# Hybrid attention block: three attention branches, gates, and output projection

A Trainium2 kernel in Tile, and a series of changes to it. Each change is traced through the code, then its result is given.

The kernel splits activations and weights into high and low F32R parts and forms each projection from three products per tile. `Stream.run` walks units of two 128-row K tiles (one for kind `mem`), issues 24 matmuls per token unit into four PSUM banks, and calls `tick()` after every third matmul. Each tick advances `clock` by half a slot and runs the deferred closures that `later` and `at_slot` put on a heap, so normalisation, constants and attention heads are interleaved with the matmuls. `manual_schedule` covers PE, DVE, Activation and Pool, so each of these engines issues its instructions in the order in which the closures issue them; that order is also the one in which reads and writes are recorded and synchronised. Attention follows from `Chain` objects that take counted resources, and a later phase computes gates, branch outputs and the final product.

## The inputs

The reference program's inputs, by name, type and shape:

~~~text
x: float32 [1, 512, 2048]
mem: float32 [1, 256, 2048]
norm_gain: float32 [1, 2048]
mem_norm_gain: float32 [1, 2048]
w_in: float32 [1, 2048, 12300]
b_forget: float32 [1, 12]
q_gain_a: float32 [1, 64]
k_gain_a: float32 [1, 64]
sinks_a: float32 [1, 12]
q_gain_b: float32 [1, 64]
k_gain_b: float32 [1, 64]
q_gain_c: float32 [1, 128]
k_gain_c: float32 [1, 128]
w_mem_kv: float32 [1, 2048, 1024]
w_branch_a: float32 [1, 768, 2048]
w_branch_b: float32 [1, 768, 2048]
w_branch_c: float32 [1, 512, 2048]
w_out: float32 [1, 2048, 2048]
~~~

## The kernel

This version passes the check below. Parts that the changes do not touch are left out, as marked.

~~~python
import heapq
import itertools
from contextlib import ExitStack
import numpy as np
import concourse.bass as bass
import concourse.tile as tile
from concourse import mybir
from concourse._compat import with_exitstack
from concourse.masks import make_identity
F32 = mybir.dt.float32
F32R = mybir.dt.float32r
AF = mybir.ActivationFunctionType
ALU = mybir.AluOpType
AX = mybir.AxisListType
PSUM = bass.MemoryType.PSUM
P = 128
D = 2048
S = 512
M = 256
KT = D // P
NT = S // P
EPS = 1e-6
NEG = -1e30
QA, KA, VA, ZA = 0, 768, 1024, 1280
QB, KB, VB, ZB, FB = 2048, 2816, 3584, 4352, 5120
QC, ZC, GATE = 5132, 5644, 6156
UK = 2
BOFF = (0, 512, 1024, 896)
BASES_B = ((15, 24, 35.5, 46, 54, 70.5), (15, 24, 34.5, 47, 58, 71.5))
BASES_A = (12, 19, 23.5, 37.5, 43, 48.5, 52, 69.5, 73.5, 78.5, 83, 89)
BASES_C = (10, 18, 26, 34)
STEPS_B = (-11, -8, -4, -2, 0, 1, 1.5, 2.5, 3, 5, 12, 12.5, 14, 15.5)
STEPS_A = (-6, -5, 0, -1.5, 6.5, 8, 11)
STEPS_C = (-7, -5, 0.5, 1, 6.5, 8, 11)
@with_exitstack
def tile_hybrid_block(ctx, tc, xT, x, memT, mem, ng, mng, w_in, b_forget, gqa, gka, sinks, gqb, gkb, gqc, gkc,
                      w_mem, w_a, w_b, w_c, w_out, relm, out):
    nc = tc.nc
    ve, ac, po, pe, sy = nc.vector, nc.scalar, nc.gpsimd, nc.tensor, nc.sync
    cp = ctx.enter_context(tc.tile_pool(name="cp", bufs=1))
    yp = ctx.enter_context(tc.tile_pool(name="yp", bufs=1))
    wp = ctx.enter_context(tc.tile_pool(name="wp", bufs=2))
    psp = tc.tile_pool(name="ps", bufs=1, space=PSUM)
    ps = psp.__enter__()
    def f32(ap):
        return ap.bitcast(F32)
    cp.tile([P, 96], F32, name="lead")
    ident = cp.tile([P, P], F32, name="ident")
    make_identity(nc, ident)
    ah = [cp.tile([P, UK, S], F32R, name=f"ah{i}", tag=f"ah{i}") for i in range(KT // UK)]
    al = [cp.tile([P, UK, S], F32R, name=f"al{i}", tag=f"al{i}") for i in range(KT // UK)]
    def place(n, name, dtype=F32):
        return yp.tile([P, 2, S], dtype, tag=f"ys{n}", name=name)
    ys = {}
    def ysv(br, i):
        if (br, i // 2) not in ys:
            ys[br, i // 2] = place({"B": 0, "A": 3, "C": 6}[br] + i // 2, f"ys{br}{i // 2}")
        return ys[br, i // 2][:, i % 2, :]
    rstdb = cp.tile([P, S], F32, name="rstdb")
    relt = cp.tile([P, 256], F32, name="relt")
    ngt = cp.tile([P, KT], F32, name="ngt")
    mngt = cp.tile([P, KT], F32, name="mngt")
    ac.dma_start(out=ngt, in_=ng)
    gains = {}
    mhalf = cp.tile([P, 8], F32, name="mhalf")
    po.memset(mhalf, -0.5)
    ac.activation(relt[:, :8], mhalf, AF.Exp)
    def late_constants():
        def gain(name, g, d):
            t = cp.tile([P, 1], F32, name=f"g_{name}")
            for o in range(0, P, d):
                sy.dma_start(out=t[o:o + d, :], in_=g)
            if name[0] == "q":
                t2 = cp.tile([P, 1], F32, name=f"gs_{name}")
                later(8, lambda t=t, t2=t2: ve.tensor_scalar(t2, t, float(np.float32(d) ** np.float32(-0.5)), None, op0=ALU.mult))
                t = t2
            gains[name] = t
        steps = [lambda: sy.dma_start(out=bfor, in_=b_forget.partition_broadcast(P))]
        steps += [lambda a=a: gain(*a) for a in (("qb", gqb, 64), ("kb", gkb, 64))]
        steps += [lambda: sy.dma_start(out=nsink, in_=sinks.partition_broadcast(P)),
                  lambda: sy.dma_start(out=relt, in_=relm), lambda: sy.dma_start(out=mngt, in_=mng),
                  lambda: po.tensor_scalar(nsink, nsink, -1.0, None, op0=ALU.mult)]
        steps += [lambda a=a: gain(*a) for a in (("qa", gqa, 64), ("ka", gka, 64), ("qc", gqc, 128), ("kc", gkc, 128))]
        for i, f in enumerate(steps):
            later(3 * i, f)
    nsink = cp.tile([P, 12], F32, name="nsink")
    bfor = cp.tile([P, 12], F32, name="bfor")
    rstds = cp.tile([P, 16], F32, name="rstds")
    rstd, rstd2, mrstd = rstds[:, 0:NT], rstds[:, NT:2 * NT], rstds[:, 2 * NT:2 * NT + 2]
    cq = cp.tile([P, NT, 12], F32, name="cq")
    cdram = nc.dram_tensor("c_rows", (12, S), F32, kind="Internal").ap()
    ysd = {n: nc.dram_tensor(f"ys_{n}", (k * P, S), F32, kind="Internal").ap() for n, k in (("A", 6), ("B", 6), ("C", 4))}
    gdr = [nc.dram_tensor(f"gates_{i}", (S, D), F32, kind="Internal").ap() for i in range(3)]
    yad = nc.dram_tensor("y_alpha", (D // 2, 1024), F32, kind="Internal").ap()
    cnt = [0]
    agenda, seq = [], itertools.count()
    clock = [0.0]
    def at_slot(t, f):
        heapq.heappush(agenda, (t, next(seq), f))
    def later(dt, f):
        at_slot(clock[0] + dt, f)
    def tick():
        clock[0] += 0.5
        while agenda and agenda[0][0] <= clock[0]:
            heapq.heappop(agenda)[2]()
        for c in list(chains):
            c.advance()
    def flush():
        assert not chains
        while agenda:
            heapq.heappop(agenda)[2]()
    chains, chain_end = [], [0.0]
    free = {"T": 2, "P": 2, "PT": 1, "Q": 3, "KH": 3, "KL": 2, "bias": 2, "cb": 2}
    def release(*names):
        for n in names:
            free[n] += 1
    class Chain:
        def __init__(self, base, steps):
            self.base = base
            self.steps = list(steps)
            chains.append(self)
        def advance(self):
            while self.steps and self.base + self.steps[0][0] <= clock[0]:
                o, takes, f = self.steps[0]
                if any(free[n] < takes.count(n) for n in takes):
                    self.base = clock[0] + 0.5 - o
                    return
                for n in takes:
                    free[n] -= 1
                self.steps.pop(0)
                f()
            if not self.steps:
                chains.remove(self)
                chain_end[0] = clock[0]
    def w_tile(which, dtype=F32R):
        return wp.tile([P, 2, 512], dtype, tag=f"w{which}", name=f"w{which}{cnt[0]}")
# ... lines 137 to 154 left out
            def low(i=i, hi=hi, lo=lo):
                ve.tensor_sub(lo[:, :n], raw[:, i, :n], f32(hi[:, :n]))
# ... lines 157 to 162 left out
    def psum_pj(name):
        return ps.tile([P, 512], F32, tag="pj", bufs=4, name=name)
    class Stream:
# ... lines 166 to 170 left out
        def add(self, name, segs, kind, act, nkt, evac, pre=None):
            banks = {}
            nu = nkt if kind == "mem" else nkt // UK
            for u in range(nu):
                self.units.append((name, segs, kind, act, evac, pre, u, nu, banks))
        def fetch(self, i):
            while self.fetched <= min(i, len(self.units) - 1):
                name, segs, kind, act, evac, pre, u, nu, banks = self.units[self.fetched]
                self.raw[self.fetched] = weights(u * P if kind == "mem" else u * UK * P, segs, kind != "mem")
                self.fetched += 1
        def load(self, i):
            while self.next_load <= min(i, len(self.units) - 1):
                j = self.next_load
                name, segs, kind, act, evac, pre, u, nu, banks = self.units[j]
                if pre is not None and kind != "mem":
                    pre(u)
                if j == 0:
                    self.loaded[j] = first_unit(segs)
                    self.fetched = 1
                else:
                    self.fetch(j)
                    self.loaded[j] = w_split(*self.raw.pop(j))
                    if kind == "mem":
                        pre(u)
                self.next_load += 1
        def run(self, i):
            self.load(i + 1)
            if i >= 8:
                self.fetch(i + 2)
            name, segs, kind, act, evac, pre, u, nu, banks = self.units[i]
            ws = self.loaded.pop(i)
            xh, xl = act(u)
            last = u == nu - 1
            if kind == "mem":
                work = [(2 * c + t, c, 0, t) for c in range(2) for t in range(2)]
            elif last:
                work = [(b, k, k, b) for b in range(4) for k in range(UK)]
            else:
                work = [(b, k, k, b) for k in range(UK) for b in range(4)]
            todo = {}
            for b, w, k, t in work:
                todo[b] = todo.get(b, 0) + 3
                if u == 0 and b not in banks:
                    banks[b] = psum_pj(f"{name}_{b}")
            fresh = set(banks) if u == 0 else set()
            seqs = []
            for b, w, k, t in work:
                hi, lo, n = ws[w]
                c = slice(t * P, (t + 1) * P)
                if kind == "chan":
                    pb = banks[b]
                    ops = [(hi[:, c], xh[:, k, :]), (hi[:, c], xl[:, k, :]), (lo[:, c], xh[:, k, :])]
                else:
                    pb = banks[b][:, :n]
                    ops = [(xh[:, k, c], hi[:, :n]), (xh[:, k, c], lo[:, :n]), (xl[:, k, c], hi[:, :n])]
                seqs.append([(b, pb, a, m) for a, m in ops])
            if i == 0:
                seqs = [[q[o] for q in seqs[4 * k:4 * k + 4]] for k in range(UK) for o in range(3)]
            done = 0
            for ops in seqs:
                for b, pb, a, m in ops:
                    todo[b] -= 1
                    pe.matmul(pb, a, m, start=b in fresh, stop=last and not todo[b])
                    fresh.discard(b)
                    done += 1
                    if last and not todo[b]:
                        evac(b, banks[b])
                    if done % 3 == 0:
                        tick()
    st = Stream()
    def act_x(u):
        return ah[u], al[u]
    tok = tc.tile_pool(name="tok", bufs=1)
    tokp = tok.__enter__()
    early = tc.tile_pool(name="early", bufs=1)
    earlyp = early.__enter__()
    def x_part(u, t, k):
        g = ngt[:, u * UK + k:u * UK + k + 1]
        ac.activation(ah[u][:, k, :], t[:, k, :], AF.Copy, scale=g)
        return lambda: ve.scalar_tensor_tensor(out=al[u][:, k, :], in0=t[:, k, :], scalar=g, in1=f32(ah[u][:, k, :]),
                                               op0=ALU.mult, op1=ALU.subtract)
    def first_unit(segs):
        (w, c0, n), = segs
        raw, h, l = w_tile("a", F32), w_tile("b"), w_tile("c")
        t = earlyp.tile([P, UK, S], F32, tag="xraw", bufs=3, name="xraw0")
        res = []
        for k in range(UK):
            sy.dma_start(out=t[:, k, :], in_=xT[k * P:(k + 1) * P, :])
            sy.dma_start(out=raw[:, k, :n], in_=w[k * P:(k + 1) * P, c0:c0 + n])
        for k in range(UK):
            hi, lo = h[:, k, :], l[:, k, :]
            low = x_part(0, t, k)
            ve.tensor_copy(hi[:, :n], raw[:, k, :n])
            ve.tensor_sub(lo[:, :n], raw[:, k, :n], f32(hi[:, :n]))
            low()
            res.append((hi, lo, n))
        return res
    def load_x(u):
        if u == 0:
            return
        t = earlyp.tile([P, UK, S], F32, tag="xraw", bufs=3, name=f"xraw{u}")
        sy.dma_start(out=t, in_=xT[u * UK * P:(u + 1) * UK * P, :].rearrange("(k p) n -> p k n", p=P))
        for k in range(UK):
            x_part(u, t, k)()
    def square_sums(src, t, c, ss):
        r = earlyp.tile([P, 1024], F32, tag="xtok", bufs=4, name=f"xt{t}{c}")
        sy.dma_start(out=r, in_=src[t * P:(t + 1) * P, c * 1024:(c + 1) * 1024])
        later(6, lambda: ac.activation(r, r, AF.Square, accum_out=ss[:, t, c:c + 1]))
    def root(ss, out_ap, n):
        v = earlyp.tile([P, n], F32, name=f"v_{n}")
        ve.tensor_tensor(v, ss[:, :, 0], ss[:, :, 1], op=ALU.add)
        ve.tensor_scalar(v, v, 1.0 / D, EPS, op0=ALU.mult, op1=ALU.add)
        power(out_ap, v, n)
    def x_norm(t0):
        ss = earlyp.tile([P, NT, 2], F32, name="ss_x")
        for n in range(2 * NT):
            at_slot(t0 + 3 * n, lambda n=n: square_sums(x, n // 2, n % 2, ss))
        at_slot(t0 + 6 * NT + 5, lambda: root(ss, rstd, NT))
        at_slot(t0 + 6 * NT + 7, lambda: ve.scalar_tensor_tensor(out=rstd2, in0=rstd, scalar=1.0 / 64, in1=rstd, op0=ALU.mult,
                                                                 op1=ALU.mult))
    def x_rows():
        bb = earlyp.tile([P, NT, P], F32, name="rstd_cols")
        ve.tensor_copy(bb, rstd.unsqueeze(2).to_broadcast([P, NT, P]))
        rb = sbank("rstd_rows")
        for t in range(NT):
            pe.matmul(rb[:, t * P:(t + 1) * P], bb[:, t, :], ident, start=(t == 0), stop=(t == NT - 1))
        ve.tensor_copy(rstdb, rb)
    def power(out_ap, v, n):
        po.tensor_tensor(out_ap, v, mhalf[:, :n], op=ALU.pow)
    def mem_norm(t0):
        ss = earlyp.tile([P, 2, 2], F32, name="ss_m")
        for k in range(4):
            at_slot(t0 + 4 * k, lambda k=k: square_sums(mem, k // 2, k % 2, ss))
        at_slot(t0 + 24, lambda: root(ss, mrstd, 2))
    def qk_tile(name, tag, n, bufs):
        return tokp.tile([P, NT, n], F32, tag=tag, bufs=bufs, name=name)
    def normalise(t, nh, hd, name, wait, bare=None):
        n = nh * hd
        r = cp.tile([P, 3, 8], F32, tag="nr", bufs=4, name=f"nr_{name}")
        ss, v, rs = (r[:, i, :nh] for i in range(3))
        tv = t.rearrange("p (h d) -> p h d", d=hd)
        def square():
            j = tokp.tile([P, 512], F32, tag="sc", bufs=2, name=f"sq_{name}")
            ac.activation(j[:, :n], t, AF.Square)
            later(1, lambda: mean(j))
        def mean(j):
            ve.tensor_reduce(ss, j[:, :n].rearrange("p (h d) -> p h d", d=hd), axis=AX.X, op=ALU.add)
            ve.tensor_scalar(v, ss, 1.0 / hd if bare is None else rstd2[:, bare:bare + 1], EPS, op0=ALU.mult, op1=ALU.add)
            power(rs, v, nh)
        def scale():
            if bare is not None:
                ve.tensor_scalar(rs, rs, rstd[:, bare:bare + 1], None, op0=ALU.mult)
            ve.tensor_tensor(tv, tv, rs.unsqueeze(2).to_broadcast([P, nh, hd]), op=ALU.mult)
        later(wait, square)
        later(wait + 3, scale)
    toks = {}
    klt, kcnt = [], [0]
    def evac_qk(key, tag, n, hd, bufs, scale=rstd, nt=NT, after=None, wait=0.5):
        nh = n // hd
        state = {}
        def f(b, pb, c0=0):
            if after is not None:
                after(b, pb)
            if b == 0:
                state["t"] = tokp.tile([P, nt, n], F32, tag=tag, bufs=bufs, name=f"t_{key}")
            t = state["t"]
            if scale is None:
                ac.copy(t[:, b, :], pb[:, c0:c0 + n])
            else:
                ac.activation(t[:, b, :], pb[:, c0:c0 + n], AF.Copy, scale=scale[:, b:b + 1])
            normalise(t[:, b, :], nh, hd, f"{key}{b}", wait, b if scale is None else None)
            if b == nt - 1:
                toks[key] = t
        return f
    def evac_v(key, nh):
        state = {}
        def f(b, pb, c0=0):
            if b == 0:
                state["v"] = tokp.tile([P, NT, nh, P], F32R, tag="V", bufs=1, name=f"V_{key}")
# ... lines 350 to 358 left out
    fl = cp.tile([P, NT, 12], F32, name="fl")
    def evac_f(b, pb):
        ve.scalar_tensor_tensor(out=fl[:, b, :], in0=pb[:, 384:396], scalar=rstd[:, b:b + 1], in1=bfor,
                                op0=ALU.mult, op1=ALU.add)
        if b == NT - 1:
            later(5, forget)
    def forget():
        def T(n):
            return earlyp.tile([P, NT * 12], F32, name=f"f_{n}")
# ... lines 368 to 386 left out
    def forget_rows(lfv):
# ... lines 388 to 392 left out
        rows = earlyp.tile([12, S], F32, name="f_rows")
        ve.tensor_copy(rows, tp[:12, :])
        zero = earlyp.tile([12, S], F32, name="f_zero")
        po.memset(zero, 0.0)
        cr = earlyp.tile([12, S], F32, name="f_cum")
# ... lines 398 to 410 left out
    def tbank(name):
        return ps.tile([P, 512], F32, tag="T", bufs=2, name=name)
    def sbank(name):
        return ps.tile([P, 512], F32, tag="S", bufs=2, name=name)
    def avbank(name):
        return ps.tile([P, 512], F32, tag="T", bufs=2, name=name)
    def heads_T(t, col, nt, name):
        tb = tbank(name)
        for k in range(nt):
            pe.transpose(tb[:, k * P:(k + 1) * P], t[:, k, col:col + P], ident)
        return tb
    def q_stack(tb, half, g, name, n=S):
        q = at.p.tile([P, S], F32R, tag="Q", bufs=3, name=name)
# ... lines 424 to 428 left out
    def k_stack(tb, half, g, name):
        kh = at.p.tile([P, S], F32R, tag="KH", bufs=3, name=name)
# ... lines 431 to 437 left out
        return kh, kl
    def split(dst_hi, dst_lo, src):
        ac.copy(dst_hi, src)
        def low():
            ve.tensor_tensor(dst_lo, src, f32(dst_hi), op=ALU.subtract)
            release("T")
        later(0.5, low)
    def pv_out(av, dst, half, name):
        def copy():
            tmp = tokp.tile([P, 512], F32, tag="sc", bufs=2, name=name)
            ac.copy(tmp[0:64, :], av[64:128, :])
            later(1, lambda: add(tmp))
        def add(tmp):
            ve.tensor_tensor(dst, av[0:64, :], tmp[0:64, :], op=ALU.add)
            release("T")
        later(0.5, copy)
    def scores(dst, q, kh, kl, i, ks):
        qs = slice(i * P, (i + 1) * P)
        pe.matmul(dst, q[:, qs], kh[:, ks], start=True, stop=False)
        pe.matmul(dst, q[:, qs], kl[:, ks], start=False, stop=True)
    def scaled(p, den, i):
        ve.reciprocal(den[:, 4 + i:5 + i], den[:, i:i + 1])
        po.tensor_scalar(p, p, den[:, 4 + i:5 + i], None, op0=ALU.mult)
    def head_B(h, kv):
        s = {}
        def s1(i):
            q, kh, kl, v, hv, cb = kv()
            if i == 0:
                s["p"] = at.p.tile([P, 1280], F32, tag="P", bufs=2, name=f"pB{h}")
                s["den"] = cp.tile([P, 16], F32, tag="den", bufs=2, name=f"denB{h}")
# ... lines 468 to 480 left out
        def sb(i):
            n = (i + 1) * P
            bi = at.p.tile([P, S], F32, tag="bias", bufs=2, name=f"biB{h}_{i}")
# ... lines 484 to 487 left out
        def s2(g):
            p = s["p"]
            if g == 0:
                s["hi"] = at.p.tile([P, 1280], F32R, tag="PH", bufs=1, name=f"phB{h}")
                s["lo"] = at.p.tile([P, 1280], F32R, tag="PL", bufs=1, name=f"plB{h}")
# ... lines 493 to 510 left out
        def done():
            release("Q", "KH", "KL", *(["cb"] if h % 2 else []))
# ... lines 513 to 520 left out
    def head_A(h, kv):
        s = {}
        def s1(pr):
            q, kh, kl, v, hv = kv()
            if pr == 0:
                bi = s["bi"] = at.p.tile([P, S], F32, tag="bias", bufs=2, name=f"biA{h}")
                po.tensor_scalar(bi[:, :256], relt, -float(slopes[h]), None, op0=ALU.mult)
                p = at.p.tile([P, 1280], F32, tag="P", bufs=2, name=f"pA{h}")
                s["den"] = cp.tile([P, 16], F32, tag="den", bufs=2, name=f"denA{h}")
# ... lines 530 to 544 left out
        def s2(g):
            pv = s["p"]
            if g == 0:
                s["hi"] = at.p.tile([P, 1280], F32R, tag="PH", bufs=1, name=f"phA{h}")
                s["lo"] = at.p.tile([P, 1280], F32R, tag="PL", bufs=1, name=f"plA{h}")
# ... lines 550 to 568 left out
        def done():
            release("Q", "bias", *(["KH", "KL"] if h % 3 == 2 else []))
# ... lines 571 to 573 left out
    def head_C(h, kv):
        s = {}
        def s1(pr):
            qh, ql, kh, kl, vh, vl = kv()
            if pr == 0:
                p = at.p.tile([P, 1280], F32, tag="P", bufs=2, name=f"pC{h}")
                s["den"] = cp.tile([P, 16], F32, tag="den", bufs=2, name=f"denC{h}")
# ... lines 581 to 595 left out
        def s2(j):
            pv = s["p"]
            if j == 0:
                s["hi"] = at.p.tile([P, 1280], F32R, tag="PH", bufs=1, name=f"phC{h}")
                s["lo"] = at.p.tile([P, 1280], F32R, tag="PL", bufs=1, name=f"plC{h}")
# ... lines 601 to 617 left out
        def done():
            release("Q", "Q", "KH", "KH")
# ... lines 620 to 622 left out
    def plan(bases, heads):
        t0 = clock[0]
        for base, steps in zip(bases, heads, strict=True):
            Chain(t0 + base, steps)
    def heads_B(part):
        cache = {}
        def prep(pr, which):
            if which == "q":
                cb = at.p.tile([P, 2, S], F32, tag="cb", bufs=2, name=f"cb{part}{pr}")
# ... lines 632 to 641 left out
            def kv():
                q, k = cache[hl // 2, "q"][hl % 2], cache[hl // 2, "k"][hl % 2]
                return q, k[0], k[1], toks[f"vB{part}"], hl, cache[hl // 2, "c"][:, hl % 2, :]
# ... lines 645 to 648 left out
    def heads_A():
# ... lines 650 to 655 left out
        def prep_k(g):
            tk = heads_T(toks["kA"], (g // 2) * P, NT, f"tkA{g}")
            kc_[g] = k_stack(tk, g % 2, gains["ka"], f"kA{g}")
            later(1, lambda: release("T"))
        def mk(h):
            def kv():
                g = h // 3
                return qc_[h // 2][h % 2], kc_[g][0], kc_[g][1], toks["vA"], g
# ... lines 664 to 667 left out
    def heads_C():
        cache = {}
        def prep_q(h):
            tq = heads_T(toks[f"qC{h // 2}"], (h % 2) * P, NT, f"tqC{h}")
            qh = at.p.tile([P, S], F32R, tag="Q", bufs=3, name=f"qhC{h}")
            ql = at.p.tile([P, S], F32R, tag="Q", bufs=3, name=f"qlC{h}")
            ac.activation(qh, tq, AF.Copy, scale=gains["qc"])
            later(1, lambda: ve.scalar_tensor_tensor(out=ql, in0=tq, scalar=gains["qc"], in1=f32(qh),
                                                     op0=ALU.mult, op1=ALU.subtract))
            cache["q", h] = (qh, ql)
            later(1, lambda: release("T"))
        def prep_k(h):
            tk = heads_T(toks["mk"], h * P, 2, f"tkC{h}")
            kh = at.p.tile([P, S], F32R, tag="KH", bufs=3, name=f"khC{h}")
            kl = at.p.tile([P, S], F32R, tag="KH", bufs=3, name=f"klC{h}")
            ac.activation(kh[:, :M], tk[:, :M], AF.Copy, scale=gains["kc"])
            later(1, lambda: ve.scalar_tensor_tensor(out=kl[:, :M], in0=tk[:, :M], scalar=gains["kc"],
                                                     in1=f32(kh[:, :M]), op0=ALU.mult, op1=ALU.subtract))
            cache["k", h] = (kh[:, :M], kl[:, :M])
            later(1, lambda: release("T"))
        def mk(h):
            def kv():
                return cache["q", h] + cache["k", h] + toks["mv"]
            return [(STEPS_C[0], ["T", "Q", "Q"], lambda: prep_q(h)), (STEPS_C[1], ["T", "KH", "KH"], lambda: prep_k(h))] + head_C(h, kv)
        return [mk(h) for h in range(4)]
    def two(f, g, split_at):
        def e(b, pb):
            f(b, pb, 0)
            g(b, pb, split_at)
        return e
    def b_chunks(part):
        c = part * 384
        st.add(f"qB{part}", [(w_in, QB + c, 384)], "tok", act_x, KT,
               evac_qk(f"qB{part}", "tq", 384, 64, 2, **({} if part else {"scale": None, "wait": 25})),
               None if part else load_x)
        segs = [(w_in, KB + c, 384)] + ([] if part else [(w_in, FB, 12)])
        st.add(f"kB{part}", segs, "tok", act_x, KT, evac_qk(f"kB{part}", "tk", 384, 64, 1, after=None if part else evac_f))
        st.add(f"vB{part}", [(w_in, VB + c, 384)], "tok", act_x, KT, evac_v(f"vB{part}", 6))
    b_chunks(0)
    n_p1 = len(st.units)
    b_chunks(1)
    n_p2 = len(st.units)
    for part in range(2):
        st.add(f"qA{part}", [(w_in, QA + part * 384, 384)], "tok", act_x, KT, evac_qk(f"qA{part}", "tq", 384, 64, 2))
    st.add("kvA", [(w_in, KA, 512)], "tok", act_x, KT, two(evac_qk("kA", "tk", 256, 64, 1), evac_v("vA", 4), 256))
    n_p3 = len(st.units)
    mact = {}
    def load_m(k0):
        if k0 == 0:
            mem_acts(0)
        if k0 % 2 == 1 and k0 + 1 < KT:
            mem_acts((k0 + 1) // 2)
    def mem_acts(u):
        t = tokp.tile([P, 512], F32, tag="sc", bufs=2, name=f"mraw{u}")
        tv = t.rearrange("p (k n) -> p k n", k=UK)
        sy.dma_start(out=tv, in_=memT[u * UK * P:(u + 1) * UK * P, :].rearrange("(k p) n -> p k n", p=P))
        hl = place(6 + u % 2, f"mhl{u}", F32R)
        h, l = (hl[:, i, :].rearrange("p (k n) -> p k n", k=UK) for i in range(2))
        mact[u] = (h, l)
        def part(k):
            g = mngt[:, u * UK + k:u * UK + k + 1]
            ac.activation(h[:, k, :], tv[:, k, :], AF.Copy, scale=g)
            later(0.5, lambda: ve.scalar_tensor_tensor(out=l[:, k, :], in0=tv[:, k, :], scalar=g, in1=f32(h[:, k, :]),
                                                       op0=ALU.mult, op1=ALU.subtract))
        for k in range(UK):
            if u == 0:
                part(k)
            else:
                later(1 + 0.5 * k, lambda k=k: part(k))
    ev_mk = evac_qk("mk", "tkC", 512, 128, 1, scale=mrstd, nt=2, wait=3)
    mvs = {}
    def evac_m(b, pb):
# ... lines 740 to 743 left out
        if t == 0:
            mvs["v"] = tokp.tile([P, 2, 2, 512], F32R, tag="VC", bufs=1, name="V_C")
        v = mvs["v"]
        ac.activation(v[:, 0, t, :], pb, AF.Copy, scale=mrstd[:, t:t + 1])
        ve.scalar_tensor_tensor(out=v[:, 1, t, :], in0=pb, scalar=mrstd[:, t:t + 1], in1=f32(v[:, 0, t, :]),
                                op0=ALU.mult, op1=ALU.subtract)
        if t == 1:
            toks["mv"] = (v[:, 0], v[:, 1])
    ev_c = [evac_qk(f"qC{i}", "tq", 256, 128, 2) for i in range(2)]
    zorder = (("B", 0), ("B", 2), ("B", 4), ("A", 0), ("A", 2), ("A", 4), ("C", 0), ("C", 2))
    zcol = {"A": ZA, "B": ZB, "C": ZC}
    def evac_z(c):
        state, mul = {}, []
        def f(b, pb):
# ... lines 758 to 761 left out
            if e == 0:
                state[b] = (at.p.tile([P, 2, S], F32, tag="cb", bufs=2, name=f"z{br}{i}") if c < 2
                            else place(b // 2, f"z{br}{i}"))
            z = state[b - e]
            ve.tensor_tensor(z[:, e, :], pb, rstdb, op=ALU.mult)
# ... lines 767 to 769 left out
            def last():
                ve.tensor_tensor(y, y, z, op=ALU.mult)
                sy.dma_start(out=ysd[br][i * P:(i + 2) * P, :].rearrange("(k p) n -> p k n", p=P), in_=y)
            mul.append((z, last))
            if b == 3:
# ... lines 775 to 778 left out
    def add_z(c):
        segs = [(w_in, zcol[br] + i * P, 2 * P) for br, i in zorder[2 * c:2 * c + 2]]
        st.add(f"z{c}", segs, "chan", act_x, KT, evac_z(c))
    add_z(0)
    st.add("mem", [(w_mem, 0, 512)], "mem", lambda u: tuple(a[:, u % UK:u % UK + 1, :] for a in mact[u // UK]), KT,
           evac_m, load_m)
    st.add("qC", [(w_in, QC, 512)], "tok", act_x, KT, two(ev_c[0], ev_c[1], 256))
# ... lines 786 to 790 left out
    NP = KT // 2
    ax, ay = {}, {}
    FIRST = (("P1", 0, 0), ("P5", 1, 1), ("P6", 2, 3), ("P4", 3, 2))
    SECOND = (("P2", 1, 0), ("P7", 0, 2), ("P3", 2, 1))
    def tiles_of(t):
        return slice(t * P, (t + 1) * P), slice(2 * P + t * P, 2 * P + (t + 1) * P)
    ring = {"R": 0}
    def r_tile(name):
        ring["R"] += 1
        return place((0, 1, 2, 6)[ring["R"] % 4], f"{name}_{ring['R']}")
    def fetch_x(xs, u, dram):
        sy.dma_start(out=xs, in_=dram[u * 2 * P:(u + 1) * 2 * P, :].rearrange("(k p) n -> p k n", p=P))
    def blocks(xs):
        return xs.rearrange("p k (t n) -> p (k t) n", t=2)
    def parts(hi, lo, src, dt=0.5):
        ac.copy(hi, src)
        later(dt, lambda: ve.tensor_tensor(lo, src, f32(hi), op=ALU.subtract))
    def x_tiles(u, name):
        ax[u] = tuple(cp.tile([P, 4, 256], F32R, tag=f"a{p}{u}", name=f"x{p}{name}{u}") for p in "hl")
        return ax[u]
    def y_tiles(u, name):
        ay[u] = tuple(gp[0].tile([P, 3, 256], F32R, tag=f"b{p}{u}", name=f"y{p}{name}{u}") for p in "hl")
        return ay[u]
    def add(out, a, b):
        ve.tensor_tensor(out, a, b, op=ALU.add)
    def sub(out, a, b):
        ve.tensor_tensor(out, a, b, op=ALU.subtract)
    def combine_both(u, xs, s, name, dx):
        bl = blocks(xs)
        a, b, c, d = (bl[:, i, :] for i in range(4))
        add(s[:, 0, :], b, d)
# ... lines 822 to 828 left out
        def second():
            sub(d, c, s[:, 1, :])
            parts(*y_tiles(u, name), bl[:, 1:4, :])
        later(dx, first)
    class Late:
        def __init__(self):
            self.units = []
            self.done = {"load": 0, "sums": 0, "early": 0, "split": 0}
        def step(self, what, i):
            while self.done[what] <= min(i, len(self.units) - 1):
                getattr(self.units[self.done[what]], what)()
                self.done[what] += 1
        def run(self, lo, hi):
            for i in range(lo, hi):
                self.step("load", i + 3)
                self.step("split", i + 1)
                later(0.5, lambda: self.step("sums", i + 2))
                later(2, lambda: self.step("early", i + 2))
                self.units[i].run()
    late = Late()
    wcnt = [0]
    def raw_tile():
        wcnt[0] += 1
        return gp[0].tile([P, 4, 512], F32, tag="raw", bufs=3, name=f"rawl{wcnt[0]}")
    def halves():
        n = wcnt[0]
        return ((w_tile("a"), w_tile("c")), (w_tile("b"), gp[0].tile([P, 2, 512], F32R, tag="wd", bufs=2, name=f"wd{n}")))
# ... lines 856 to 860 left out
    class Product:
        def __init__(self, dram, c, u, second, tags, banks, done, pre=None):
            self.dram, self.c, self.u, self.second, self.tags = dram, c, u, second, tags
            self.banks, self.done, self.pre = banks, done, pre
        def load(self):
            w, c, k = self.dram, self.c, 2 * self.u * P
            if self.pre is not None:
                self.pre(self.u)
            self.raw = raw = raw_tile()
            if self.second:
                sy.dma_start(out=raw[:, 0:2, :], in_=w[k + P:k + 2 * P, c:c + 1024].rearrange("p (a n) -> p a n", a=2))
                sy.dma_start(out=raw[:, 2, :], in_=w[k:k + P, c + 512:c + 1024])
            else:
                sy.dma_start(out=raw[:, 0:2, :], in_=w[k:k + P, c:c + 1024].rearrange("p (a n) -> p a n", a=2))
                sy.dma_start(out=raw[:, 2:4, :], in_=w[k + P:k + 2 * P, c:c + 1024].rearrange("p (a n) -> p a n", a=2))
# ... lines 876 to 893 left out
        def early(self):
            self.low = self.half(0)
        def split(self):
            self.low()
            later(1.5, self.half(1))
        def run(self):
            u = self.u
            xh, xl = ay[u] if self.second else ax[u]
            count = [0]
            for n, (m, xa, wa) in enumerate(SECOND if self.second else FIRST):
                hi, lo = self.w[wa]
                for t in range(2):
                    if u == 0:
                        self.banks[m, t] = gp[1].tile([P, 512], F32, tag=self.tags[n], name=f"{m}_{wcnt[0]}_{t}")
                    o = self.banks[m, t]
                    c = slice(t * P, (t + 1) * P)
                    for i, (x, w) in enumerate(((xh, hi), (xl, hi), (xh, lo))):
                        mm(count, o, x[:, xa, c], w, start=(u == 0 and i == 0), stop=(u == NP - 1 and i == 2))
                    if u == NP - 1:
                        self.done(m, t, o)
    TAGS = ("b0", "b1", "b2", "b3")
    class Blocks:
        def __init__(self, w, c, tags, finish, resid=None):
            self.w, self.c, self.tags, self.finish, self.resid = w, c, tags, finish, resid
            self.R, self.X, self.P5, self.banks = {}, {}, {}, {}
        def plan(self, g, done, pre=None):
            for u in range(NP):
                late.units.append(Product(self.w, self.c, u, g, self.tags[g], self.banks, done, pre))
        def quarters(self, t):
            return tuple(self.R[h, t][:, i, :] for h in range(2) for i in range(2))
        def tiles(self, t):
            for h in range(2):
                self.R[h, t] = r_tile("R")
# ... lines 927 to 932 left out
        def first_1(self, m, t, o):
# ... lines 934 to 943 left out
            elif m == "P4":
                sub(c21, c21, o)
                if self.resid is not None:
                    R, X = self.R, self.X
# ... lines 948 to 965 left out
        def add_resid(self, h, t):
            add(self.R[h, t], self.R[h, t], self.X[h, t])
# ... lines 968 to 984 left out
    def plan_x(left):
        def one(u, xs, s, free_at):
            fetch_x(xs, u, xT)
            def norm():
                for k in range(2):
                    ve.scalar_tensor_tensor(out=xs[:, k, :], in0=xs[:, k, :], scalar=ngt[:, 2 * u + k:2 * u + k + 1],
                                            in1=rstdb, op0=ALU.mult, op1=ALU.mult)
            later(3.5, norm)
            later(4, lambda: combine_both(u, xs, s, "x", max(0.5, free_at - clock[0])))
        def low(u, at):
            t = raw_tile()
            one(u, t[:, 0:2, :], t[:, 2, :].rearrange("p (k n) -> p k n", k=2), at)
        def high(u, at):
            n = 2 if u % 2 else 4
            one(u, place(n, f"xs{u}"), place(n + 1, f"ss{u}")[:, 0, :].rearrange("p (k n) -> p k n", k=2), at)
# ... lines 1000 to 1008 left out
    def gates(gi, cpair):
        c = cpair * 1024
        def finish(h, t, r):
            def fin():
                ac.activation(r, r, AF.Sigmoid)
                ac.dma_start(out=gdr[gi][tiles_of(t)[h], c:c + 1024].rearrange("p (a n) -> p a n", a=2), in_=r)
            later(4, fin)
# ... lines 1016 to 1024 left out
    BR = (("B", w_b, 3, 1, 0), ("A", w_a, 3, 0, 3), ("C", w_c, 2, 2, 6))
    y_split = {}
    y_acc = {}
    def plan_ys():
        def one(br, p, q):
            xs = place(3 + q % 2, f"y{br}{p}")
            fetch_x(xs, p, ysd[br])
            def two():
                h = cp.tile([P, UK, S], F32R, tag=f"ah{q}", name=f"ysh{q}")
                l = cp.tile([P, UK, S], F32R, tag=f"al{q}", name=f"ysl{q}")
# ... lines 1035 to 1041 left out
    class Branch:
        def __init__(self, cg, bi, p, banks, g):
            self.cg, self.bi, self.p, self.banks, self.g = cg, bi, p, banks, g
        def load(self):
            br, w, npair, gi, base = BR[self.bi]
            self.raw = raw_tile()
            sy.dma_start(out=self.raw[:, 0:2, :],
                         in_=w[self.p * 2 * P:(self.p + 1) * 2 * P, self.cg * 512:(self.cg + 1) * 512]
                         .rearrange("(k p) n -> p k n", p=P))
        def sums(self):
            pass
        def early(self):
            pass
# ... lines 1055 to 1064 left out
        def run(self):
            br, w, npair, gi, base = BR[self.bi]
            xh, xl = y_split[base + self.p]
            first, last = self.p == 0, self.p == npair - 1
            if first:
                self.banks["tags"] = tags = TAGS[2 * (ucnt[0] % 2):][:2]
                for b in range(4):
                    self.banks[b] = gp[1].tile([P, 512], F32, tag=tags[b // 2], name=f"u{br}{self.cg}_{b}")
                ucnt[0] += 1
            count = [0]
            for b in range(4):
                c = slice(b * P, (b + 1) * P)
                for k in range(2):
                    for i, (x, wt) in enumerate(((xh, self.hi), (xl, self.hi), (xh, self.lo))):
                        mm(count, self.banks[b], x[:, k, c], wt[:, k, :], start=(first and k == 0 and i == 0),
                           stop=(last and k == 1 and i == 2))
                if last:
                    self.evac(b)
            if self.cg == 3 and last and self.bi == 0:
                plan_y()
# ... lines 1085 to 1101 left out
        def one(u):
            xs = blocks(place(3 + u % 2, f"ya{u}"))
            sy.dma_start(out=xs, in_=yad[u * P:(u + 1) * P, :].rearrange("p (k n) -> p k n", n=256))
            later(5, lambda: parts(*x_tiles(u, "y"), xs, 1))
        for u in range(6):
            later((1, 3, 8, 10, 15, 17)[u], lambda u=u: one(u))
    def flip(cg, y, tags):
        def pair(q):
            u = 2 * cg + q
            banks = []
            for j in range(2):
                bank = gp[1].tile([P, 512], F32, tag=tags[q if cg < 3 else 1], name=f"yt{u}_{j}")
# ... lines 1114 to 1117 left out
        def out(u, banks):
# ... lines 1119 to 1123 left out
            def sums():
# ... lines 1125 to 1128 left out
                if cg < 3:
                    sy.dma_start(out=yad[u * P:(u + 1) * P, :].rearrange("p (k n) -> p k n", n=256), in_=xa)
                parts(*y_tiles(u, "y"), xb[:, 0:3, :], 1)
                if cg == 3:
# ... lines 1133 to 1136 left out
    for cg in range(4):
        for bi, (br, w, npair, gi, base) in enumerate(BR):
            banks, g = {}, {}
            for p in range(npair):
                late.units.append(Branch(cg, bi, p, banks, g))
    n_branch = len(late.units)
    def outputs(cpair, tags):
        c = cpair * 1024
        cols = slice(c, c + 1024)
        def finish(h, t, r):
            (ac if h else sy).dma_start(out=out[tiles_of(t)[h], cols].rearrange("p (a n) -> p a n", a=2), in_=r)
        return Blocks(w_out, c, [[TAGS[i] for i in g] for g in tags], finish, resid=x)
    left = outputs(0, ((3, 0, 1, 2), (0, 1, 2)))
    right = outputs(1, ((3, 1, 0, 2), (3, 1, 0)))
# ... lines 1151 to 1158 left out
    right.plan(1, right.second_2, lambda u: right.load_resid() if u == 0 else None)
    def run(lo, hi):
        for k in range(lo, hi):
            st.run(k)
    manual = tc.manual_schedule(engines={mybir.EngineType.PE, mybir.EngineType.DVE, mybir.EngineType.Activation, mybir.EngineType.Pool})
    manual.__enter__()
    wz = earlyp.tile([P, S], F32R, name="wz")
    ve.memset(rstdb, 0.0)
    ve.tensor_copy(wz, rstdb)
    wb = tbank("warm_up")
    for _ in range(5):
        pe.matmul(wb, wz[:, :P], wz, start=True, stop=True)
    st.load(1)
    at_slot(40, late_constants)
    x_norm(20)
    at_slot(56, x_rows)
    mem_norm(60)
    run(0, n_p1)
    early.__exit__(None, None, None)
    atp = tc.tile_pool(name="at", bufs=1)
    at.p = atp.__enter__()
    for e in range(2):
        kt = at.p.tile([P, S], F32R, name=f"kl{e}", tag=f"kl{e}")
        po.memset(f32(kt[64:128, :]), 0.0)
        klt.append(kt)
    plan(BASES_B[0], heads_B(0))
    run(n_p1, n_p2)
    plan(BASES_B[1], heads_B(1))
    run(n_p2, n_p3)
    plan(BASES_A, heads_A())
    run(n_p3, n_p4)
    plan(BASES_C, heads_C())
    k = n_p4
    while k < n_p5 - 8 and (chains or k < n_p4 + 10 or clock[0] < chain_end[0] + 1.5):
        run(k, k + 1)
        k += 1
    assert not chains
    atp.__exit__(None, None, None)
    tok.__exit__(None, None, None)
    with tc.tile_pool(name="gp", bufs=1) as pool:
        gp.append(pool)
        plan_x(4 * (n_p5 - k))
        run(k, n_p5)
        psp.__exit__(None, None, None)
        with tc.tile_pool(name="pl", bufs=2, space=PSUM) as pool:
            gp.append(pool)
            late.run(0, n_gates - 8)
            plan_ys()
            late.run(n_gates - 8, len(late.units))
            flush()
        manual.__exit__(None, None, None)
_NAMES = ["xT", "x", "memT", "mem", "ng", "mng", "w_in", "b_forget", "gqa", "gka", "sinks", "gqb", "gkb", "gqc", "gkc",
          "w_mem", "w_a", "w_b", "w_c", "w_out", "relm"]
def kernel(**inputs):
    import concourse.bacc as bacc
    from concourse.bass_utils import run_bass_kernel_spmd
    def layer(n):
        return np.asarray(inputs[n])[0]
    xi, mi = layer("x"), layer("mem")
    rel = np.arange(P)[:, None] + P - np.arange(2 * P)[None, :]
    relm = np.where((rel >= 0) & (rel < P), rel, 1e33).astype(np.float32)
    vals = {
        "xT": xi.T, "x": xi, "memT": mi.T, "mem": mi,
        "ng": layer("norm_gain").reshape(KT, P).T, "mng": layer("mem_norm_gain").reshape(KT, P).T,
        "w_in": layer("w_in"), "b_forget": layer("b_forget").reshape(1, 12), "sinks": layer("sinks_a").reshape(1, 12),
# ... lines 1224 to 1231 left out
    for n in _NAMES:
        a = np.ascontiguousarray(vals[n])
        arrays[f"in_{n}_dram"] = a
        args[n] = nc.dram_tensor(f"in_{n}_dram", a.shape, mybir.dt.from_np(a.dtype), kind="ExternalInput").ap()
    out = nc.dram_tensor("out_0_dram", (S, D), F32, kind="ExternalOutput").ap()
# ... lines 1237 to 1241 left out
~~~

## The check

Each version is built for the chip and then run in the instruction-level simulator with its race detector on. The run must end, and the outputs must be finite and agree with the reference within bounds. A version can fail by a data race (a PSUM bank conflict among them), a semaphore race, a deadlock, NaN or inf, wrong values, a read of memory that it has not written, or a refusal by the build. The simulator fills memory that was never written with NaN and refuses most reads of bytes that still belong to an earlier tile. Tile gives a tile its slot at its first write; tiles of one tag take their slots in the order in which the code first writes them, while other ready work may be reordered; a deadlock over slots is found when the kernel is built.

## Change 1, to the kernel above

~~~diff
--- before.py
+++ after.py
@@ -66,23 +66,21 @@
     po.memset(mhalf, -0.5)
     ac.activation(relt[:, :8], mhalf, AF.Exp)
     def late_constants():
-        def gain(name, g, d):
+        sy.dma_start(out=mngt, in_=mng)
+        sy.dma_start(out=bfor, in_=b_forget.partition_broadcast(P))
+        sy.dma_start(out=nsink, in_=sinks.partition_broadcast(P))
+        later(20, lambda: po.tensor_scalar(nsink, nsink, -1.0, None, op0=ALU.mult))
+        sy.dma_start(out=relt, in_=relm)
+        for name, g, d in (("qa", gqa, 64), ("ka", gka, 64), ("qb", gqb, 64), ("kb", gkb, 64), ("qc", gqc, 128), ("kc", gkc, 128)):
             t = cp.tile([P, 1], F32, name=f"g_{name}")
             for o in range(0, P, d):
                 sy.dma_start(out=t[o:o + d, :], in_=g)
             if name[0] == "q":
                 t2 = cp.tile([P, 1], F32, name=f"gs_{name}")
-                later(8, lambda t=t, t2=t2: ve.tensor_scalar(t2, t, float(np.float32(d) ** np.float32(-0.5)), None, op0=ALU.mult))
+                later(20, lambda t=t, t2=t2, d=d: ve.tensor_scalar(t2, t, float(np.float32(d) ** np.float32(-0.5)), None,
+                                                                   op0=ALU.mult))
                 t = t2
             gains[name] = t
-        steps = [lambda: sy.dma_start(out=bfor, in_=b_forget.partition_broadcast(P))]
-        steps += [lambda a=a: gain(*a) for a in (("qb", gqb, 64), ("kb", gkb, 64))]
-        steps += [lambda: sy.dma_start(out=nsink, in_=sinks.partition_broadcast(P)),
-                  lambda: sy.dma_start(out=relt, in_=relm), lambda: sy.dma_start(out=mngt, in_=mng),
-                  lambda: po.tensor_scalar(nsink, nsink, -1.0, None, op0=ALU.mult)]
-        steps += [lambda a=a: gain(*a) for a in (("qa", gqa, 64), ("ka", gka, 64), ("qc", gqc, 128), ("kc", gkc, 128))]
-        for i, f in enumerate(steps):
-            later(3 * i, f)
     nsink = cp.tile([P, 12], F32, name="nsink")
     bfor = cp.tile([P, 12], F32, name="bfor")
     rstds = cp.tile([P, 16], F32, name="rstds")
@@ -244,6 +242,7 @@
     tokp = tok.__enter__()
     early = tc.tile_pool(name="early", bufs=1)
     earlyp = early.__enter__()
+    acc = earlyp.tile([P, UK, S], F32, name="acc")
     def x_part(u, t, k):
         g = ngt[:, u * UK + k:u * UK + k + 1]
         ac.activation(ah[u][:, k, :], t[:, k, :], AF.Copy, scale=g)
@@ -264,6 +263,7 @@
             ve.tensor_sub(lo[:, :n], raw[:, k, :n], f32(hi[:, :n]))
             low()
             res.append((hi, lo, n))
+        later(1, lambda: ac.activation(acc, t, AF.Square))
         return res
     def load_x(u):
         if u == 0:
@@ -272,22 +272,22 @@
         sy.dma_start(out=t, in_=xT[u * UK * P:(u + 1) * UK * P, :].rearrange("(k p) n -> p k n", p=P))
         for k in range(UK):
             x_part(u, t, k)()
-    def square_sums(src, t, c, ss):
-        r = earlyp.tile([P, 1024], F32, tag="xtok", bufs=4, name=f"xt{t}{c}")
-        sy.dma_start(out=r, in_=src[t * P:(t + 1) * P, c * 1024:(c + 1) * 1024])
-        later(6, lambda: ac.activation(r, r, AF.Square, accum_out=ss[:, t, c:c + 1]))
-    def root(ss, out_ap, n):
-        v = earlyp.tile([P, n], F32, name=f"v_{n}")
-        ve.tensor_tensor(v, ss[:, :, 0], ss[:, :, 1], op=ALU.add)
-        ve.tensor_scalar(v, v, 1.0 / D, EPS, op0=ALU.mult, op1=ALU.add)
-        power(out_ap, v, n)
-    def x_norm(t0):
-        ss = earlyp.tile([P, NT, 2], F32, name="ss_x")
-        for n in range(2 * NT):
-            at_slot(t0 + 3 * n, lambda n=n: square_sums(x, n // 2, n % 2, ss))
-        at_slot(t0 + 6 * NT + 5, lambda: root(ss, rstd, NT))
-        at_slot(t0 + 6 * NT + 7, lambda: ve.scalar_tensor_tensor(out=rstd2, in0=rstd, scalar=1.0 / 64, in1=rstd, op0=ALU.mult,
-                                                                 op1=ALU.mult))
+        sq = earlyp.tile([P, UK, S], F32, tag="xsq", bufs=2, name=f"xsq{u}")
+        def square():
+            ac.activation(sq, t, AF.Square)
+            po.tensor_tensor(acc, acc, sq, op=ALU.add)
+        later(1.5, square)
+    def x_norm():
+        ones = earlyp.tile([P, 2], F32, name="ones")
+        po.memset(ones, 1.0)
+        b = sbank("x_ss")
+        ve.tensor_tensor(acc[:, 0, :], acc[:, 0, :], acc[:, 1, :], op=ALU.add)
+        for t in range(NT):
+            pe.matmul(b[:, 2 * t:2 * t + 2], acc[:, 0, t * P:(t + 1) * P], ones, start=(t == 0), stop=(t == NT - 1))
+        v = earlyp.tile([P, NT], F32, name="v_x")
+        ve.tensor_scalar(v, b[:, :2 * NT].rearrange("p (t c) -> p t c", c=2)[:, :, 0], 1.0 / D, EPS, op0=ALU.mult, op1=ALU.add)
+        power(rstd, v, NT)
+        later(2, lambda: ve.scalar_tensor_tensor(out=rstd2, in0=rstd, scalar=1.0 / 64, in1=rstd, op0=ALU.mult, op1=ALU.mult))
     def x_rows():
         bb = earlyp.tile([P, NT, P], F32, name="rstd_cols")
         ve.tensor_copy(bb, rstd.unsqueeze(2).to_broadcast([P, NT, P]))
@@ -299,9 +299,18 @@
         po.tensor_tensor(out_ap, v, mhalf[:, :n], op=ALU.pow)
     def mem_norm(t0):
         ss = earlyp.tile([P, 2, 2], F32, name="ss_m")
+        def load(t, c):
+            r = earlyp.tile([P, 1024], F32, tag="xtok", bufs=2, name=f"xt{t}{c}")
+            sy.dma_start(out=r, in_=mem[t * P:(t + 1) * P, c * 1024:(c + 1) * 1024])
+            later(10, lambda: ac.activation(r, r, AF.Square, accum_out=ss[:, t, c:c + 1]))
+        def finish():
+            v = earlyp.tile([P, 2], F32, name="v_m")
+            ve.tensor_tensor(v, ss[:, :, 0], ss[:, :, 1], op=ALU.add)
+            ve.tensor_scalar(v, v, 1.0 / D, EPS, op0=ALU.mult, op1=ALU.add)
+            power(mrstd, v, 2)
         for k in range(4):
-            at_slot(t0 + 4 * k, lambda k=k: square_sums(mem, k // 2, k % 2, ss))
-        at_slot(t0 + 24, lambda: root(ss, mrstd, 2))
+            at_slot(t0 + 6 * k, lambda k=k: load(k // 2, k % 2))
+        at_slot(t0 + 32, finish)
     def qk_tile(name, tag, n, bufs):
         return tokp.tile([P, NT, n], F32, tag=tag, bufs=bufs, name=name)
     def normalise(t, nh, hd, name, wait, bare=None):
@@ -1169,11 +1178,12 @@
     for _ in range(5):
         pe.matmul(wb, wz[:, :P], wz, start=True, stop=True)
     st.load(1)
-    at_slot(40, late_constants)
-    x_norm(20)
-    at_slot(56, x_rows)
-    mem_norm(60)
-    run(0, n_p1)
+    at_slot(20, late_constants)
+    at_slot(36.5, x_norm)
+    run(0, 8)
+    mem_norm(clock[0] + 4)
+    later(20, x_rows)
+    run(8, n_p1)
     early.__exit__(None, None, None)
     atp = tc.tile_pool(name="at", bufs=1)
     at.p = atp.__enter__()
~~~

The change derives `rstd` from squares of the `xT` tiles, summed in `acc` and reduced by matmuls with `ones`, and it reschedules `late_constants`, `mem_norm` and `x_rows`. Two things are to be checked: whether `acc` is set by unit 0's square before any add and holds all eight units when `x_norm` reads it, and whether each `xtok` slot's square is issued before a later `load` reuses that slot.

A `tok` unit issues 24 matmuls and each third one adds 0.5 to `clock`, so a unit lasts four slots. `st.load(1)` runs at slot 0: `first_unit` queues `later(1, lambda: ac.activation(acc, t, AF.Square))`, which writes all of `acc` at slot 1, and `load_x(1)` queues its `square` for 1.5. `run(i)` loads unit i+1 at slot 4i, so the adds of units 1 to 7 are issued at 1.5, 5.5 and on to 25.5. `at_slot(36.5, x_norm)` comes after them all, and before `x_rows` at 52 and the first `mean` of `qB0` at 54.5 read its results. The set precedes the first add, and `x_norm` reads a sum of eight units.

After `run(0, 8)` the clock is 32, so `mem_norm` starts at 36. Its loads are issued at 36, 42, 48 and 54, and their squares ten slots later at 46, 52, 58 and 64. `xtok` has `bufs=2`: the load at 48 takes the slot squared at 46, and the load at 54 the one squared at 52. `finish` at 68 follows the last square. Each slot's square is issued before its next load.

Verdict: it passes the check.

Result: the version passed the check.

## Change 2, on top of change 1

~~~diff
--- before.py
+++ after.py
@@ -707,7 +707,7 @@
     def b_chunks(part):
         c = part * 384
         st.add(f"qB{part}", [(w_in, QB + c, 384)], "tok", act_x, KT,
-               evac_qk(f"qB{part}", "tq", 384, 64, 2, **({} if part else {"scale": None, "wait": 25})),
+               evac_qk(f"qB{part}", "tq", 384, 64, 2, **({} if part else {"scale": None, "wait": 12})),
                None if part else load_x)
         segs = [(w_in, KB + c, 384)] + ([] if part else [(w_in, FB, 12)])
         st.add(f"kB{part}", segs, "tok", act_x, KT, evac_qk(f"kB{part}", "tk", 384, 64, 1, after=None if part else evac_f))
~~~

The change shortens the delay before the normalisation of `qB0` from 25 to 12 slots. Two things are to be checked: whether `rstd2`, written two slots after `x_norm` runs at slot 36.5, is issued before the first `mean` of `qB0` reads it, and whether each `sc` tile's `mean` is issued before the `square` that takes the same slot.

Unit 7 of `qB0` starts at slot 28 and works bank by bank, six matmuls each, with half a slot per three matmuls. `evac` is called before the tick of the sixth, so the banks are evacuated at 28.5, 29.5, 30.5 and 31.5. With `"wait": 12` the `square` calls fall at 40.5, 41.5, 42.5 and 43.5, and each `mean` one slot later, the first at 41.5. `x_norm` at 36.5 issues `power(rstd, v, NT)` and queues the write of `rstd2` for 38.5. That write is issued three slots ahead of its first reader, and `scale`, first at 43.5, also follows the write of `rstd`.

The tag `sc` has `bufs=2`, so bank 2 takes bank 0's slot and bank 3 takes bank 1's. Bank 0's `mean` is issued at 41.5 and bank 2's `square` at 42.5; bank 1's `mean` is issued at 42.5 and bank 3's `square` at 43.5. The last two means come by 44.5, while `kB0` first squares at 61. Every slot is read before it is taken again.

Verdict: it passes the check.

Result: the version passed the check.

## Change 3, to the kernel above

~~~diff
--- before.py
+++ after.py
@@ -698,7 +698,7 @@
     def b_chunks(part):
         c = part * 384
         st.add(f"qB{part}", [(w_in, QB + c, 384)], "tok", act_x, KT,
-               evac_qk(f"qB{part}", "tq", 384, 64, 2, **({} if part else {"scale": None, "wait": 25})),
+               evac_qk(f"qB{part}", "tq", 384, 64, 2, **({} if part else {"scale": None, "wait": 12})),
                None if part else load_x)
         segs = [(w_in, KB + c, 384)] + ([] if part else [(w_in, FB, 12)])
         st.add(f"kB{part}", segs, "tok", act_x, KT, evac_qk(f"kB{part}", "tk", 384, 64, 1, after=None if part else evac_f))
~~~

The change shortens the delay before the normalisation of `qB0` from 25 to 12 slots, with `x_norm(20)` as it was. Two things are to be checked: whether the write of `rstd2` is issued before the first `mean` of `qB0` reads it, and whether `root` has issued the write of `rstd` before `scale` multiplies `rs` by it.

`x_norm(20)` puts `root(ss, rstd, NT)` at slot 20 + 6·4 + 5 = 49 and the write of `rstd2` at 20 + 24 + 7 = 51. Unit 7 of `qB0` starts at slot 28, four slots per unit, and evacuates bank 0 after six matmuls, when `clock` stands at 28.5. `later(wait, square)` with `wait` 12 gives 40.5, and `later(1, lambda: mean(j))` gives 41.5. There `mean` issues a `ve.tensor_scalar` whose scalar is `rstd2[:, bare:bare + 1]`. The four banks do this at 41.5, 42.5, 43.5 and 44.5, all ahead of 51. `rstd2` is a slice of `rstds`, and its column has no write before it, so the read meets unwritten memory.

`scale` is queued at `wait + 3`, which gives 43.5 to 46.5 for the four banks, and it reads `rstd[:, bare:bare + 1]`. `root` issues the write of `rstd` only at 49, so this is a second fault in the same tile. The `mean` of bank 0 at 41.5 is met two slots earlier.

Verdict: it reads memory that it has not written, or goes out of bounds.

Result: the version read memory that it had not written, or went out of bounds.

~~~text
RuntimeError: Attempt to read data for sbuf tensor rstds_99 (id: 30) accessed memory that's uninitialized
~~~

## Change 4, to the kernel above

~~~diff
--- before.py
+++ after.py
@@ -72,7 +72,7 @@
                 sy.dma_start(out=t[o:o + d, :], in_=g)
             if name[0] == "q":
                 t2 = cp.tile([P, 1], F32, name=f"gs_{name}")
-                later(8, lambda t=t, t2=t2: ve.tensor_scalar(t2, t, float(np.float32(d) ** np.float32(-0.5)), None, op0=ALU.mult))
+                later(8, lambda: ve.tensor_scalar(t2, t, float(np.float32(d) ** np.float32(-0.5)), None, op0=ALU.mult))
                 t = t2
             gains[name] = t
         steps = [lambda: sy.dma_start(out=bfor, in_=b_forget.partition_broadcast(P))]
~~~

The change drops the default arguments `t=t, t2=t2` from the deferred lambda in `gain`, so both names are looked up when the agenda runs it. Two things are to be checked: whether `t` in the lambda then names the tile that the gain DMA filled, and whether `t2` then names the tile belonging to that same call of `gain`.

`gain` is a function, and its lambda holds references to the local names `t` and `t2`, which it resolves when it is called. Directly after `later(8, lambda: ...)` the same call executes `t = t2`. `late_constants` runs at slot 40 and step 1, the gain `qb`, at 43, so the lambda runs at 51, long after that assignment. By then `t` names the tile `gs_qb`, no longer the tile `g_qb` that the two 64-row DMAs filled.

Each call of `gain` has its own locals, and `t2` is bound once per call, so `t2` still names `gs_qb`; `d` is likewise that call's 64. The instruction issued at 51 therefore is a `ve.tensor_scalar` with `gs_qb` as both output and input. This scaling is the tile's only write, and it must read the tile first, so the input is memory never written. The gains `qa` and `qc` are made at 61 and 67 and repeat the fault at 69 and 75; `qb` is met first.

Verdict: it reads memory that it has not written, or goes out of bounds.

Result: the version read memory that it had not written, or went out of bounds.

~~~text
RuntimeError: Attempt to read data for sbuf tensor gs_qb_575 (id: 95) accessed memory that's uninitialized
~~~
